# A change to a kernel

A Trainium2 kernel in raw Bass. Each change is traced through the code before it is run; then its result is given, and at the end why.

## The inputs

From the reference program:

~~~python
D_MODEL = 1024
BATCH = 1
SEQ = 256
DEPTH = 1
D_MIX = D_MODEL
MLA_HEADS = 8
MLA_NOPE = 64
MLA_ROPE = 32
MLA_V = 64
MLA_Q_RANK = 384
MLA_KV_RANK = 256
ROPE_BASE = 10000.0
MOBA_HEADS = 8
MOBA_HEAD_DIM = 64
MOBA_BLOCK = 256
MOBA_TOPK = 3
Q_BLOCK = 128
D_FF = 2816
FFN_RES = 0.5
EPS = 1e-6
NEG_INF = -1e30
IN_SPLITS = (MLA_Q_RANK, MLA_KV_RANK, MLA_ROPE,
             MOBA_HEADS * MOBA_HEAD_DIM, MOBA_HEADS * MOBA_HEAD_DIM, MOBA_HEADS * MOBA_HEAD_DIM)
D_IN = sum(IN_SPLITS)
D_CAT = MLA_HEADS * MLA_V + MOBA_HEADS * MOBA_HEAD_DIM
DEPTH_2 = 2
CHUNK = 64
N_MIXERS = 4
NORM_EPS = 1e-6
PLE_DIM = 256
SSD_D_INNER = 2 * D_MODEL
SSD_HEAD_DIM = 64
SSD_HEADS = SSD_D_INNER // SSD_HEAD_DIM
SSD_GROUPS = 4
SSD_HEADS_PER_GROUP = SSD_HEADS // SSD_GROUPS
SSD_STATE = 128
SSD_CONV = 4
SSD_CONV_DIM = SSD_D_INNER + 2 * SSD_GROUPS * SSD_STATE
SSD_IN_DIM = SSD_D_INNER + SSD_CONV_DIM + SSD_HEADS
RET_HEADS = 4
RET_QK_DIM = D_MODEL // RET_HEADS
DIFF_HEADS = 8
def setup_inputs(seed=0):
    out = dict(first_inputs(seed))
    for name, value in second_inputs(seed + 1).items():
        if name != "x":
            out[name + "_2"] = value
    return out
def setup_inputs(seed=0):
    import zlib
    import numpy as np
    out = dict(_drawn_inputs(seed))
    spreads = {}
    factors = {'ffn1_norm': 4.05,
     'mix_norm': 4.4,
     'mla_q_norm': 8.0,
     'mla_kv_norm': 8.0,
     'ffn2_norm': 5.013,
     'ffn_norm_2': 5.385,
     'ple_norm_2': 5.606,
     'ret_norm_2': 3.23}
    for name, (base, spread) in spreads.items():
        noise = np.random.default_rng([zlib.crc32(name.encode()), seed]).standard_normal(out[name].shape)
        drawn = base * np.exp(spread * noise) if base else spread * noise
        out[name] = __import__('jax').numpy.asarray(drawn.astype(out[name].dtype))
    for name, factor in factors.items():
        out[name] = (out[name] * factor).astype(out[name].dtype)
    return out
~~~

## The kernel

This version passes the check below. Parts that the changes do not touch are left out, as marked.

~~~python
from contextlib import ExitStack
import numpy as np
import concourse.bass as bass
from concourse import mybir
ALU = mybir.AluOpType
ACT = mybir.ActivationFunctionType
AX_X = mybir.AxisListType.X
F32 = mybir.dt.float32
F32R = mybir.dt.float32r
I32 = mybir.dt.int32
U32 = mybir.dt.uint32
P = 128
S = 256
NT = S // P
D = 1024
KD = D // P
# ... lines 17 to 19 left out
BANK = 512
FF = 2816
PAIRS = FF // (2 * P)
UNIT = 2048
RING = 4
HIGHS = 3
# ... lines 26 to 29 left out
LATENT = Q_RANK + KV_RANK + ROPE
# ... lines 31 to 36 left out
SSD_HEADS, SSD_GROUPS, SSD_P = 32, 4, 64
HEADS_OF_GROUP = SSD_HEADS // SSD_GROUPS
SSD_RING = 4
TURN_BANKS = ((0, 1, 6, 7, 2, 3, 4, 5), (4, 5, 6, 7, 0, 1, 2, 3))
# ... lines 41 to 43 left out
GROUP = DI // SSD_GROUPS
# ... lines 45 to 57 left out
PEER_HEADS, KEYS, TOPK = 8, 128, 16
SLOTS = 8
ROWS = NT * PEER_HEADS
DIAGS = 4
EARLY_HEADS = 2
EARLY_ROWS = 8
HEAD_AT = {2: 1, 3: 13, 4: 25, 5: 40, 6: 56, 7: 72}
# ... lines 65 to 70 stand in the diff
C_INV = C_MASKT + TRI
C_IOTA = C_INV + HALF
# ... lines 73 to 78 left out
(N_FFN1, N_MIX, N_FFN2, N_FINAL1, N_SSD, N_PEER0, N_PLE0, N_RET, N_PEER1, N_PLE1, N_FINAL) = range(11)
T_OF = {n: i for i, n in enumerate((N_FFN1, N_MIX, N_FFN2, N_SSD, N_PEER0, N_PLE0, N_RET, N_PEER1, N_PLE1))}
ROW_OF = {n: i for i, n in enumerate((N_FINAL1, N_PEER0, N_PEER1, N_FINAL))}
(E_FFN1, E_MIX, E_FFN2, E_SSD, E_RET) = range(5)
BUSY_BEFORE = {N_FFN1: 3, N_MIX: 3, N_FFN2: 3, N_SSD: 10}
# ... lines 84 to 92 stand in the diff
H_OF = {N_MIX: 1, N_FFN2: 2, N_FINAL1: 3, N_PEER0: 4, N_PLE0: 5, N_RET: 6, N_PEER1: 7, N_PLE1: 8, N_FINAL: 9}
U_FFN = 3 * PAIRS
U_MIX = 3 + 4 + 2 + 2 + 1 + 4
U_SSD = 1 + CONV_PAIRS + 8 + 8
U_PEER = 1 + 8
U_PLE = 4 + 1
U_RET = 8 + 8 + 8 + 8
A_FFN1 = 0
A_MIX = A_FFN1 + U_FFN
# ... lines 102 to 104 left out
A_PLE0 = A_PEER0 + U_PEER
A_RET = A_PLE0 + U_PLE
A_PEER1 = A_RET + U_RET
A_PLE1 = A_PEER1 + U_PEER
UNITS = A_PLE1 + U_PLE
WHOLE = (A_PEER0 + 1, A_PEER1 + 1)
# ... lines 111 to 116 stand in the diff
    c[:, C_ID:C_ID + P] = i == j
    c[:, C_TRI:C_TRI + P] = i <= j
# ... lines 119 to 141 left out
def build(nc, x, pos_row, pos_col, consts_d, ret_consts_d, vecs_d, gains_d, gain_cols_d, wide_d, units_d, conv_d, pt_d, uv0, uv1, out):
    with ExitStack() as ctx:
        def sb(name, shape, dt=F32):
            return ctx.enter_context(nc.sbuf_tensor(name, shape, dt))
        def sem(name):
            return ctx.enter_context(nc.semaphore(name))
# ... lines 148 to 151 left out
        bank = [ctx.enter_context(nc.psum_tensor(f"bank{i}", [P, BANK], F32)) for i in range(8)]
        h = sb("h", [P, NT, D])
        xn = sb("xn", [P, NT, D])
        xT = (sb("xT_hi", [P, KD, S], F32R),
              sb("xT_lo", [P, KD, S], F32R))
        lw, w_lo = twins("lw", [P, RING, UNIT])
        w_hi = sb("w_hi", [P, HIGHS, UNIT], F32R)
# ... lines 159 to 183 left out
        ARENA = 23808
        arena, arena_rounded = twins("arena", [P, ARENA])
# ... lines 186 to 198 left out
        at = [0]
# ... lines 200 to 222 left out
        at = [at_k]
# ... lines 224 to 227 left out
        at = [at_soft]
# ... lines 229 to 241 left out
        at = [0]
# ... lines 243 to 266 left out
        at = [0]
# ... lines 268 to 279 left out
        at = [0]
# ... lines 281 to 283 left out
        score = region(at, "score", ROWS + 1, 2 * KEYS)
# ... lines 285 to 288 left out
        q_rows = diag.rearrange("p (t e) c -> p t (e c)", t=NT)
        keys = wide[:, :].rearrange("p (r k) -> p r k", k=KEYS)
# ... lines 291 to 296 stand in the diff
        top_f = sb("top_f", [P, 2, TOPK])
        sel_s = sb("sel_s", [P, TOPK])
# ... lines 299 to 318 left out
        gain_loaded = [sem(f"gain_loaded{i}") for i in range(2)]
        wide_loaded = sem("wide_loaded")
# ... lines 321 to 328 stand in the diff
        stored = sem("stored")
        dve_order = sem("dve_order")
# ... lines 331 to 338 left out
        tile_dve = sem("tile_dve")
        first_tile = sem("first_tile")
        gate_first = sem("gate_first")
# ... lines 342 to 416 left out
        rv_act = sem("rv_act")
        rv_dve = sem("rv_dve")
# ... lines 419 to 444 left out
        pg_ready = sem("pg_ready")
# ... lines 446 to 450 left out
        def wait_h(eng, n, t):
            if n == N_FFN1:
                eng.wait_ge(x_loaded[t], 16)
            elif n == N_SSD:
                eng.wait_ge(normed, 2 * N_FINAL1 + t + 1)
            else:
                eng.wait_ge(h_ready, 2 * (H_OF[n] - 1) + t + 1)
# ... lines 458 to 460 left out
        def _(sp):
            def load_unit(u, slot, stored=0):
                sp.dma_start(lw[:, slot, :], units_d[u + stored]).then_inc(lw_loaded[slot], 16)
# ... lines 464 to 469 left out
            def load_units(first, end, stored=0):
                turns = (end - first) // RING
                if turns:
                    with sp.Fori(0, turns) as i:
                        for u in range(first, first + RING):
                            sp.wait_ge(lw_used, RING * i + (u - RING + 1))
                            load_unit(RING * i + u, u % RING, stored)
                for u in range(first + turns * RING, end):
                    sp.wait_ge(lw_used, u - RING + 1)
# ... lines 479 to 483 left out
            for layer, first in enumerate((A_PLE0 + 1, A_PLE1 + 1)):
# ... lines 485 to 495 left out
                sp.wait_ge(row_landed[SLOTS - 2], 16 * (layer + 1) * (ROWS * TOPK // SLOTS))
                loaded = first
            load_units(loaded, UNITS)
            for t in range(NT):
                sp.wait_ge(normed, 2 * N_FINAL + t + 1)
# ... lines 501 to 503 left out
        def _(pool):
            def gathers(layer):
                table = (uv0, uv1)[layer]
                done = layer * ROWS * TOPK
                def two_rows(pair):
                    for par in range(2):
                        if pair == 0 and par == 0:
                            pool.wait_ge(expert_early, layer + 1)
                        else:
                            pool.wait_ge(expert_ready, layer * (ROWS + 1) + 2 * pair + par + 1)
                        for k in range(TOPK):
                            if (pair, par, k) == (0, 0, EARLY_ROWS):
                                pool.wait_ge(expert_ready, layer * (ROWS + 1) + 1)
                            slot = k % SLOTS
                            pool.wait_ge(slot_free, done + SLOTS * layer + (2 * pair + par) * TOPK + k + 1)
# ... lines 519 to 523 left out
                for pair in range(ROWS // 2):
# ... lines 525 to 529 left out
            for t in range(NT):
                nc.gpsimd.tensor_tensor(
                    y[:, t, :].rearrange("p (h c) -> p h c", c=SSD_P), xs[:, t, :].rearrange("p (h c) -> p h c", c=SSD_P),
# ... lines 533 to 538 stand in the diff
        def peer_rows(rows):
            for pair in range(ROWS // 2):
                rows(2 * pair, 2 * TOPK * pair)
# ... lines 542 to 549 left out
        def _(act):
# ... lines 551 to 555 left out
            def copy(o, i):
                return nc.scalar.activation(o, i, ACT.Copy)
            units_split = [0]
# ... lines 559 to 572 stand in the diff
                        high_part(u)
                units_split[0] = max(units_split[0], min(last, UNITS))
            def multiplied(n, ahead=AHEAD):
                split(n + ahead)
                act.wait_ge(lw_used, n)
            def load_gain(n):
                act.dma_start(gain[:, ROW_OF[n] % 2, :], gains_d[ROW_OF[n]].partition_broadcast(P)).then_inc(gain_loaded[ROW_OF[n] % 2], 16)
            def square_root_table(i):
                nc.scalar.activation(warm[:, i:i + 1], ident[:, 0:1], ACT.Sqrt)
            def norm(n, ahead=0):
# ... lines 583 to 588 left out
                for t in range(NT):
# ... lines 590 to 592 left out
                    nc.scalar.activation(rt[:, t:t + 1], ss[:, t:t + 1], ACT.Sqrt, bias=eps, scale=1.0 / D).then_inc(root_ready, 1)
# ... lines 594 to 604 left out
            def sigmoid_table(i):
                nc.scalar.activation(warm[:, i:i + 1], ident[:, 0:1], ACT.Sigmoid)
            def root_tile(n, t):
# ... lines 608 to 610 left out
                nc.scalar.activation(rt[:, t:t + 1], ss[:, t:t + 1], ACT.Sqrt, bias=eps, scale=1.0 / D).then_inc(root_ready, 1)
            def high_tile(n, t, ks=range(KD)):
                for k in ks:
                    half, at = k // HALF_KD, k % HALF_KD
                    if at == 0:
                        act.wait_ge(tile_turned, 2 * TILE_NO[n, t] + half + 1)
                    ins = nc.scalar.activation(xT[0][:, k, t * P:(t + 1) * P], bank[TILE_BANKS[n][t][half]][:, at * P:(at + 1) * P],
                                               ACT.Identity, scale=gain_col[:, T_OF[n], k:k + 1])
                    if at == HALF_KD - 1:
                        ins.then_inc(tile_act, 1)
            def ffn(f):
                first = (A_FFN1, A_FFN2)[f]
                def silu(j, i=0):
                    act.wait_ge(lw_used, i * 12 + (first + (3 * j + 1 if j else 2)))
# ... lines 625 to 643 left out
            def attention():
                multiplied(A_MIX + 3)
                copy(u1[:, 0, 0:LATENT // 2], bank[0][:, 0:LATENT // 2])
                copy(u1[:, 0, LATENT // 2:], bank[1][:, 0:LATENT // 2]).then_inc(latent_act, 1)
                def mqk_copy(i):
                    multiplied(A_MIX + 3 + i + 1)
                    copy(mqkT[:, 2 * i:2 * i + 2, :], bank[4 + i][:, :].rearrange("p (k s) -> p k s", s=S)).then_inc(mqk_act, 1)
# ... lines 651 to 726 left out
            def ssd():
# ... lines 728 to 781 left out
                def silu(c):
                    act.wait_ge(z_ready, NT * (c + 1))
                    for t in range(NT):
                        part = z[:, t, c * BANK:(c + 1) * BANK]
# ... lines 786 to 813 left out
            def retention():
# ... lines 815 to 823 left out
                def silu(i):
                    for t in range(NT):
                        nc.scalar.activation(rgate[:, t, i * BANK:(i + 1) * BANK], bank[2 * (i % 2) + t][:, :], ACT.Silu).then_inc(rg_ready, 1)
# ... lines 827 to 837 left out
                act.wait_ge(lw_used, A_RET + 24)
                silu(RET_HEADS - 1)
                group_turn(1)
            def peer(layer):
                first = (A_PEER0, A_PEER1)[layer]
                def queries(i):
# ... lines 844 to 846 left out
                    copy(pqT[:, i % 2], bank[4 + i % 2][:, :].rearrange("p (k s) -> p k s", s=S)).then_inc(pq_act, 1)
                def scores(i):
                    act.wait_ge(score_done, 8 * layer + i + 1)
                    src = bank[6 + i % 2][:, :].rearrange("p (t k) -> p t k", t=NT)
                    for t in ((slice(0, NT),) if i < 7 else (slice(0, 1), slice(1, 2))):
                        dst = score[:, 0:ROWS, :].rearrange("p (t r) k -> p t r k", t=NT)[:, t, i, :]
                        copy(dst, src[:, t, :]).then_inc(score_act, 1)
                def softmax_exp(row):
                    act.wait_ge(sel_ready, row + (layer * (ROWS + 1) + 1))
                    nc.scalar.activation(exps[:, :], sel_s[:, :], ACT.Exp, bias=neg_top[:, 0:1],
                                         accum_out=exp_sum[:, 0:1]).then_inc(exp_ready, 1)
                def first_query(t):
                    if t == 0:
                        act.wait_ge(q_done, layer + 1)
                    else:
                        act.wait_ge(lw_used, first + 2)
                    copy(q_rows[:, t, :], bank[(0, 7)[t]][:, 0:2 * KEYS]).then_inc(q_copied, 1)
# ... lines 864 to 873 left out
                copy(score[:, PEER_HEADS, :], bank[6][:, 2 * KEYS:4 * KEYS]).then_inc(score_act, 1)
# ... lines 875 to 877 left out
                def beside(slot):
# ... lines 879 to 887 left out
                    if slot == PROJ_AT - 8:
                        split((A_PLE0, A_PLE1)[layer] + 1)
                        act.wait_ge(pt_loaded, 16 * (layer + 1))
                        copy(pT[0], pt_whole).then_inc(pT_high, 1)
# ... lines 892 to 895 left out
                def two_rows(row, slot):
                    for par in range(2):
                        for k in range(TOPK):
                            act.wait_ge(dot_done, (layer * ROWS + row + par) * TOPK + k + 1)
                            nc.scalar.activation(act_h[par][:, k:k + 1], hid[par][:, k:k + 1], ACT.Gelu).then_inc(gelu_done, 1)
                            beside(slot + par * TOPK + k)
                            if k == 7:
                                softmax_exp(row + par + 1)
                peer_rows(two_rows)
            def ple(layer):
                n, first = (N_PLE0, N_PLE1)[layer], (A_PLE0, A_PLE1)[layer] + 1
                def sigmoid(c, t):
                    if t == 0:
                        act.wait_ge(gate_first, 2 * layer + c + 1)
# ... lines 910 to 944 stand in the diff
            norm(N_FFN1, A_FFN1 + 1)
            act.dma_start(consts[:, C_FIRST:], consts_d[:, C_FIRST:]).then_inc(others_loaded, 16)
# ... lines 947 to 950 left out
            load_gain(N_FINAL1)
            load_gain(N_PEER0)
# ... lines 953 to 957 left out
            norm(N_FINAL1)
            norm(N_SSD)
# ... lines 960 to 966 stand in the diff
            ple(1)
        @block.vector
        def _(dve):
            n_dve = [0]
            V = nc.vector
            def link(ins):
                n_dve[0] += 1
# ... lines 974 to 991 stand in the diff
                    if u not in WHOLE:
                        low_part(u)
                units_split[0] = max(units_split[0], min(last, UNITS))
            def multiplied(n):
                split(n + AHEAD)
                dve.wait_ge(lw_used, n)
# ... lines 998 to 1000 left out
            def norm(n, ahead=0):
# ... lines 1002 to 1011 left out
                                               ALU.mult, ALU.mult).then_inc(normed, 1)
                if n != N_FFN1:
# ... lines 1014 to 1020 stand in the diff
                            split(ahead)
                        dve.wait_ge(xT_act, 4 * WHOLE_NO[n] + b + 1)
                        for e in range(2):
                            k = 2 * b + e
                            ins = V.scalar_tensor_tensor(xT[1][:, k, :], bank[TURN_BANK + b][:, e * S:(e + 1) * S], gain_col[:, T_OF[n], k:k + 1],
                                                         xT[0][:, k, :].bitcast(F32), ALU.mult, ALU.subtract)
                        ins.then_inc(xT_dve, 1)
            def scale_tile(n, t):
                dve.wait_ge(root_ready, NT * n + t + 1)
                link(V.reciprocal(rs[:, t:t + 1], rt[:, t:t + 1]))
                if n == N_FINAL:
                    if t == 0:
                        wait_gain(dve, n)
                    V.scalar_tensor_tensor(xn[:, t, :], h[:, t, :], rs[:, t:t + 1], gain[:, ROW_OF[n] % 2, :],
                                           ALU.mult, ALU.mult).then_inc(normed, 1)
                else:
                    V.tensor_scalar(xn[:, t, :], h[:, t, :], rs[:, t:t + 1], None, ALU.mult).then_inc(normed, 1)
            def low_tile(n, t, ks=range(KD)):
                for k in ks:
                    half, at = k // HALF_KD, k % HALF_KD
                    if at == 0:
                        dve.wait_ge(tile_act, 2 * TILE_NO[n, t] + half + 1)
                    ins = V.scalar_tensor_tensor(xT[1][:, k, t * P:(t + 1) * P], bank[TILE_BANKS[n][t][half]][:, at * P:(at + 1) * P],
                                                 gain_col[:, T_OF[n], k:k + 1], xT[0][:, k, t * P:(t + 1) * P].bitcast(F32),
                                                 ALU.mult, ALU.subtract)
                    if at == HALF_KD - 1:
                        ins.then_inc(tile_dve, 1)
# ... lines 1048 to 1050 left out
            def add_to_h(sources, scale=None, last=True):
                for i, (b, t, c) in enumerate(sources):
                    part = h[:, t, c:c + BANK]
# ... lines 1054 to 1065 left out
            def ffn(f):
                first = (A_FFN1, A_FFN2)[f]
                def hidden(j, i=0):
# ... lines 1069 to 1078 left out
                    V.tensor_tensor(hT[1][:, j % 2], h_full[:, :, :], hT[0][:, j % 2].bitcast(F32), ALU.subtract).then_inc(hT_ready, 1)
# ... lines 1080 to 1211 left out
            def group_norm(m, g, src, gate):
# ... lines 1213 to 1216 left out
                for t in range(NT):
                    part = src[:, t, g * GROUP:(g + 1) * GROUP]
# ... lines 1219 to 1252 left out
            def ssd():
# ... lines 1254 to 1270 left out
                def cums():
# ... lines 1272 to 1274 left out
                    both, low = slice(0, 2 * SSD_HEADS), slice(SSD_HEADS, 2 * SSD_HEADS)
# ... lines 1276 to 1306 left out
                def carry(g):
                    part = slice(g * GROUP, (g + 1) * GROUP)
# ... lines 1309 to 1314 left out
                def gate_y(g, tiles=range(NT)):
# ... lines 1316 to 1319 left out
                    for t in tiles:
                        part = y[:, t, g * GROUP:(g + 1) * GROUP]
# ... lines 1322 to 1376 left out
            def peer(layer):
# ... lines 1378 to 1382 left out
                def sums(of, n):
                    half = n // EARLY_ROWS
# ... lines 1385 to 1491 left out
                def weigh(row, par):
                    dve.wait_ge(exp_ready, row + (layer * (ROWS + 1) + 1))
                    V.reciprocal(exp_inv[:, :], exp_sum[:, :]).then_inc(top_order, 1)
                    dve.wait_ge(top_order, order(row, 27))
                    V.tensor_scalar(weight[par][:, :], exps[:, :], exp_inv[:, 0:1], None, ALU.mult).then_inc(top_order, 1)
                def picked(row, n):
                    dve.wait_ge(top_order, order(row, n))
                def spread(s, par, k):
                    dve.wait_ge(gelu_done, s + (layer * ROWS * TOPK + 1))
                    dve.wait_ge(slot_free, s + (layer * ROWS * TOPK + SLOTS * (layer + 1) - DIAGS + 1))
                    V.tensor_scalar(diag[:, k % DIAGS, :], ident, act_h[par][:, k:k + 1], weight[par][:, k:k + 1],
                                    ALU.mult, ALU.mult).then_inc(diag_ready, 1)
# ... lines 1504 to 1509 left out
                def beside(slot):
# ... lines 1511 to 1515 left out
                    if slot == PROJ_AT - 5:
                        dve.wait_ge(pT_high, layer + 1)
                        V.tensor_tensor(pT[1], pt_whole, pT[0].bitcast(F32), ALU.subtract).then_inc(pT_low, 1)
# ... lines 1519 to 1526 left out
                def add_tile(tile):
                    dve.wait_ge(slot_free, (layer + 1) * SLOTS + (layer * NT + tile + 1) * PEER_HEADS * TOPK)
                    add_to_h([(2 * tile + c, tile, c * BANK) for c in range(2)])
                def two_rows(first, slots):
                    tile = first // PEER_HEADS
                    for par in range(2):
                        row = first + par
                        ahead = pick(row + 1, 1 - par)
                        n, start = None, SECOND_FROM if row == 0 else 0
                        for k in range(TOPK):
# ... lines 1537 to 1549 stand in the diff
                                n = next(ahead, None) if k >= start else None
                            if k == 10:
                                weigh(row + 1, 1 - par)
# ... lines 1553 to 1588 stand in the diff
            norm(N_MIX)
            attention()
# ... lines 1591 to 1601 left out
        def _(pe):
            unit = [0]
# ... lines 1604 to 1606 left out
            def next_unit(u=None, i=0):
                if u is None:
                    while unit[0] in WHOLE:
# ... lines 1610 to 1621 stand in the diff
                return mm(o, lhsT[1], rhs[0], False, stop, **more)
            def arrived(k):
                if arriving[0] and k % 2 == 0:
                    pe.wait_ge(arriving[0][0], arriving[0][1] + k // 2 + 1)
            def both(parts, *at):
                return [a[at] for a in parts]
            def stay_busy(b, products):
                for _ in range(products):
                    mm(bank[b][:, 0:S], zeros, consts[:, 0:S], True, True)
# ... lines 1631 to 1645 left out
            def turn_tile(n, t):
                pe.wait_ge(normed, NT * n + t + 1)
                for half in range(2):
                    for at in range(HALF_KD):
                        k = half * HALF_KD + at
                        ins = nc.tensor.transpose(bank[TILE_BANKS[n][t][half]][:, at * P:(at + 1) * P], xn[:, t, k * P:(k + 1) * P], ident)
                    ins.then_inc(tile_turned, 1)
            ALL = slice(None)
# ... lines 1654 to 1656 left out
            def turned_steps(outs, src, u=None, i=0, units_left=None):
                w = [a.rearrange("p (k n) -> p k n", k=KD) for a in next_unit(u, i)]
                for e in range(2):
                    if e == 1 and units_left is not None:
                        pe.wait_ge(lw_used, units_left)
                    for k in range(KD):
# ... lines 1663 to 1665 left out
                        if (e, k) == (1, KD - 1):
                            arriving[0] = None
                            ins.then_inc(lw_used, 1)
# ... lines 1669 to 1671 left out
            def rows(*layer):
                for _ in row_steps(*layer):
                    pass
            def row_steps(outs, src, kts, width, by_tile=False):
                K, at_k = sum(kts), 0
                for n in kts:
                    w = [a[:, 0:n * width].rearrange("p (k n) -> p k n", n=width) for a in next_unit()]
                    if by_tile and at_k + n == K:
                        for o, t, a, b in outs:
# ... lines 1681 to 1685 left out
                            ins.then_inc((first_tile, lw_used)[t], 1)
                        yield
                        break
                    for k in range(n):
                        arrived(at_k + k)
                        for o, t, a, b in outs:
                            ins = product(o, both(src, ALL, at_k + k, slice(t * P, (t + 1) * P)), both(w, ALL, k, slice(a, b)),
                                          at_k + k == 0, at_k + k == K - 1)
                        if k == n - 1:
                            ins.then_inc(lw_used, 1)
# ... lines 1696 to 1717 stand in the diff
                    for g in range(2):
                        w = [a.rearrange("p (k n) -> p k n", k=KD) for a in next_unit(u + g, i)]
                        whole, halved = [range(KD)], [range(KD // 2), range(KD // 2, KD)]
                        for part, ft in ((part, ft) for part in (halved if (u, g) == (A_FFN1, 0) and j == 0 else whole) for ft in range(2)):
                            for k in part:
# ... lines 1723 to 1729 stand in the diff
                        ins.then_inc(lw_used, 1)
                def down(u, j, i=0):
                    w = [a.rearrange("p (e n) -> p e n", e=2) for a in next_unit(u, i)]
                    pe.wait_ge(hT_ready, i * 4 + (PAIRS * f + j + 1))
                    for t, ft in ([(t, ft) for ft in range(2) for t in range(NT)] if j < PAIRS - 1 else
                                  [(t, ft) for t in range(NT) for ft in range(2)]):
                        for c in range(2):
                            ins = product(bank[4 + 2 * t + c][:, :], both(hT, ALL, j % 2, ft, slice(t * P, (t + 1) * P)),
# ... lines 1738 to 1740 left out
                    ins.then_inc(lw_used, 1)
# ... lines 1742 to 1749 left out
            def attention():
                half = LATENT // 2
# ... lines 1752 to 1853 left out
            def group_out(m, src, srcT):
# ... lines 1855 to 1878 left out
                outs = [bank[TURN_BANKS[m][2 + t]][:, :] for t in range(NT)]
# ... lines 1880 to 1900 left out
            def ssd():
# ... lines 1902 to 1987 left out
                    if i >= SSD_LAG:
                        outputs(i - SSD_LAG)
# ... lines 1990 to 2005 stand in the diff
                    turned_pair(halves(bank[i % 4]), xT)
                pe.wait_ge(rotated, 8)
                pe.wait_ge(rv_act, 4)
                pe.wait_ge(rv_dve, 4)
# ... lines 2010 to 2037 left out
            def peer(layer):
# ... lines 2039 to 2051 left out
                def first_query(t):
                    for k in range(KD):
                        if k % HALF_KD == 0:
                            pe.wait_ge(tile_dve, 2 * TILE_NO[n, t] + k // HALF_KD + 1)
# ... lines 2056 to 2059 left out
                    else:
                        ins.then_inc(lw_used, 2)
# ... lines 2062 to 2072 left out
                for b in range(4):
                    mm(bank[b][:, :], zeros, consts[:, 0:BANK], True, True).then_inc(slot_free, SLOTS // 4)
# ... lines 2075 to 2079 left out
                def projection():
# ... lines 2081 to 2083 left out
                    for c in range(2):
                        for t in range(NT):
                            for k in range(2):
                                ins = product(bank[4 + 2 * c + t][:, :], both(pT, ALL, k, slice(t * P, (t + 1) * P)),
                                              both(w, ALL, k, slice(c * BANK, (c + 1) * BANK)), k == 0, k == 1)
                                if (c, t, k) == (1, 1, 1):
                                    ins.then_inc(lw_used, 1)
# ... lines 2091 to 2107 left out
                def two_rows(row, slots):
                    tile = row // PEER_HEADS
                    for par in range(2):
                        for k in range(TOPK):
                            pe.wait_ge(diag_ready, (layer * ROWS + row + par) * TOPK + k + 1)
                            for c in range(2):
                                ins = mm(bank[2 * tile + c][:, :], diag[:, k % DIAGS, :], rows_uv[:, k % SLOTS, D + c * BANK:D + (c + 1) * BANK],
                                         False, True, skip_group_check=True)
                            ins.then_inc(slot_free, 1)
# ... lines 2117 to 2126 stand in the diff
            norm(N_MIX)
            attention()
# ... lines 2129 to 2133 left out
            ple(N_PLE0)
# ... lines 2135 to 2137 left out
def blocks(w, first, last, step, kts):
    k_tiles = np.asarray(w).reshape(-1, P, w.shape[-1])
    for a in range(first, last, step):
        k = 0
        for n in kts:
            part = k_tiles[k:k + n, :, a:a + step].transpose(1, 0, 2).reshape(P, -1)
# ... lines 2144 to 2214 left out
~~~

## The check

Each version is built for the chip and then run in the instruction-level simulator with its race detector on. The run must end, and the outputs must be finite and agree with the reference within bounds. A version can fail by a data race, a semaphore race, a deadlock, NaN or inf, wrong values, a read of memory that it has not written, or a refusal by the build. The simulator fills memory that was never written with NaN and refuses most reads of bytes that still belong to an earlier tile. The race detector takes semaphore waits and drains, with what follows from them, as order. Queue order serves between TensorE's matmuls and transposes, except in the row-tile case below; on another engine it does not order a compute instruction's write after an earlier compute instruction's read, whatever the distance. It also counts as data races, when nothing orders them, two engines on one PSUM bank and 32-partition quadrant, reads included; two matmuls from different row tiles of one tiling mode into one bank and quadrant; and two Pool instructions in which different Q7 cores both read or both write the same 16 partitions, the cores being counted from each operand's start partition. A wait on an engine's compute instruction covers its earlier compute instructions. Most reads of SBUF or PSUM bytes last written under another tensor's name are refused, padding included.

## Change 1, to the kernel above

~~~diff
--- before.py
+++ after.py
@@ -65,6 +65,7 @@
 HEAD_SLOTS = KD
 PROJ_AT, PROJ_SLOTS = 92, 8
 SECOND_FROM = 2
+AT_ONCE = 12
 C_ID, C_EPS, C_FIRST = 0, 128, 132
 C_TRI, C_STRI, C_MASK = C_FIRST, C_FIRST + 128, C_FIRST + 256
 C_MASKT = C_MASK + TRI
@@ -84,9 +85,11 @@
 WHOLE_NO = {n: i for i, n in enumerate(BUSY_BEFORE)}
 TURN_BANK = 4
 TILE_NO = {(n, t): NT * i + t for i, n in enumerate((N_PEER0, N_PLE0, N_RET, N_PEER1, N_PLE1)) for t in range(NT)}
-TILE_BANKS = {N_PEER0: ((2, 3), (4, 5)), N_PEER1: ((2, 3), (4, 5)), N_PLE0: ((0, 1), (2, 3)), N_RET: ((4, 6), (5, 7)), N_PLE1: ((0, 1), (2, 3))}
+TILE_BANKS = {N_PEER0: ((2, 3), (4, 5)), N_PEER1: ((2, 3), (4, 5)), N_PLE0: ((0, 1), (1, 3)), N_RET: ((4, 6), (5, 7)), N_PLE1: ((0, 1), (1, 3))}
 HALF_KD = KD // 2
 TURN_FIRST = 9
+GATE_TURN, NEXT_TURN = 12, 9
+RET_TURN = 9
 ADD_AT = PEER_HEADS * TOPK + 3
 SQUARE_AT, SCALE_AT, TURN_AT, HIGH_AT = ADD_AT + 4, ADD_AT + 8, ADD_AT + 11, ADD_AT + 12
 LOW_AT = HIGH_AT + HALF_KD
@@ -111,6 +114,11 @@
 LOADS = {u: sum(v not in WHOLE for v in range(u % RING, u + 1, RING)) for u in range(UNITS)}
 SPLIT_UNITS = [u for u in range(UNITS) if u not in WHOLE]
 SPLIT_NO = {u: i for i, u in enumerate(SPLIT_UNITS)}
+ASIDE = (A_PLE0 + 4, A_PLE1 + 4)
+HIGH_UNITS = [u for u in SPLIT_UNITS if u not in ASIDE]
+HIGH_NO = {u: i for i, u in enumerate(HIGH_UNITS)}
+HALVED = (A_FFN1, *range(A_PLE0 + 1, A_PLE0 + 5), A_RET, *range(A_PLE1 + 1, A_PLE1 + 5))
+HALVED_NO = {u: i for i, u in enumerate(HALVED)}
 def shape_constants():
     c = np.zeros((P, C_END), np.float32)
     i, j = np.arange(P)[:, None], np.arange(P)[None, :]
@@ -291,6 +299,9 @@
         at = [0]
         ple_gate = region(at, "ple_gate", NT, D)
         ple_mul = region(at, "ple_mul", NT, D)
+        hi_aside = arena_rounded[:, (SLOTS - 2) * 2 * D:(SLOTS - 1) * 2 * D]
+        def high_of(u):
+            return hi_aside if u in ASIDE else w_hi[:, HIGH_NO[u] % HIGHS, :]
         pt_whole = vecs[:, 0:2 * S].rearrange("p (k s) -> p k s", s=S)
         top_v = sb("top_v", [P, 2, TOPK])
         top_i = sb("top_i", [P, 2, TOPK], U32)
@@ -321,8 +332,8 @@
         lw_loaded = [sem(f"lw_loaded{i}") for i in range(RING)]
         lw_used = sem("lw_used")
         warm_set = sem("warm_set")
-        first_hi = sem("first_hi")
-        first_lo = sem("first_lo")
+        half_hi = sem("half_hi")
+        half_lo = sem("half_lo")
         hi_ready = sem("hi_ready")
         lo_ready = sem("lo_ready")
         ret_loaded = sem("ret_loaded")
@@ -533,6 +544,7 @@
                     vecs[:, V_SKIP:V_SKIP + SSD_HEADS].unsqueeze(2).to_broadcast([P, SSD_HEADS, SSD_P]),
                     ALU.mult).then_inc(skip_ready, 1)
             gathers(0)
+            pool.wait_ge(lw_used, A_PLE0 + 2)
             nc.gpsimd.dma_start(wide[:, :], wide_d[1].partition_broadcast(P)).then_inc(wide_loaded, 16)
             gathers(1)
             pool.wait_ge(gather_turn, 2 * ROWS * TOPK)
@@ -559,14 +571,14 @@
             def high_part(u, i=0):
                 no = SPLIT_NO[u]
                 act.wait_ge(lw_loaded[u % RING], i * (12 // RING * 16) + 16 * LOADS[u])
-                if no >= HIGHS:
-                    act.wait_ge(lw_used, i * 12 + (SPLIT_UNITS[no - HIGHS] + 1))
-                if u == A_FFN1 and i == 0:
+                if u not in ASIDE and no >= HIGHS:
+                    act.wait_ge(lw_used, i * 12 + (HIGH_UNITS[HIGH_NO[u] - HIGHS] + 1))
+                if u in HALVED and i == 0:
                     half = UNIT // 2
-                    copy(w_hi[:, 0, 0:half], lw[:, 0, 0:half]).then_inc(first_hi, 1)
-                    copy(w_hi[:, 0, half:], lw[:, 0, half:]).then_inc(hi_ready, 1)
+                    copy(high_of(u)[:, 0:half], lw[:, u % RING, 0:half]).then_inc(half_hi, 1)
+                    copy(high_of(u)[:, half:], lw[:, u % RING, half:]).then_inc(hi_ready, 1)
                     return
-                copy(w_hi[:, no % HIGHS, :], lw[:, u % RING, :]).then_inc(hi_ready, 1)
+                copy(high_of(u), lw[:, u % RING, :]).then_inc(hi_ready, 1)
             def split(last):
                 for u in range(units_split[0], min(last, UNITS)):
                     if u not in WHOLE:
@@ -910,35 +922,35 @@
                     else:
                         act.wait_ge(lw_used, first + 2 * (c + 1))
                     nc.scalar.activation(ple_gate[:, t, c * BANK:(c + 1) * BANK], bank[2 * c + t][:, :], ACT.Sigmoid).then_inc(pg_ready, 1)
-                split(first + 1)
+                split(first + 2)
                 square_root_table(n)
+                split(first + 3)
                 root_tile(n, 1)
-                split(first + 2)
+                split(first + 4)
                 high_tile(n, 1)
-                split(first + 3)
-                sigmoid_table(layer)
                 if layer == 0:
                     act.wait_ge(slot_free, ROWS * TOPK + SLOTS)
                     act.dma_start(ret_consts[:, :], ret_consts_d).then_inc(ret_loaded, 16)
+                    load_gain(N_FINAL)
+                sigmoid_table(layer)
                 sigmoid(0, 0)
-                split(first + 4)
-                sigmoid(0, 1)
                 sigmoid(1, 0)
                 following = (N_RET, N_FINAL)[layer]
                 square_root_table(following)
-                split(A_RET + 1 if layer == 0 else UNITS)
                 root_tile(following, 0)
+                if layer == 0:
+                    high_tile(N_RET, 0)
                 sigmoid_table(layer)
+                sigmoid(0, 1)
+                if layer == 0:
+                    split(A_RET + 2)
                 sigmoid(1, 1)
+                square_root_table(following)
                 if layer == 0:
-                    high_tile(N_RET, 0, range(HALF_KD))
-                    split(A_RET + 2)
-                    high_tile(N_RET, 0, range(HALF_KD, KD))
-                    square_root_table(N_RET)
                     root_tile(N_RET, 1)
+                    split(A_RET + 3)
                     high_tile(N_RET, 1)
                 else:
-                    square_root_table(n)
                     root_tile(N_FINAL, 1)
             act.dma_start(consts[:, 0:C_FIRST], consts_d[:, 0:C_FIRST]).then_inc(consts_loaded, 16)
             act.dma_start(gain_col[:, :, :], gain_cols_d).then_inc(gain_col_loaded, 16)
@@ -960,7 +972,6 @@
             load_gain(N_PEER1)
             ssd()
             peer(0)
-            load_gain(N_FINAL)
             ple(0)
             retention()
             peer(1)
@@ -974,18 +985,20 @@
                 ins.then_inc(dve_order, 1)
                 dve.wait_ge(dve_order, n_dve[0])
             units_split = [0]
-            def first_low(half):
-                dve.wait_ge((first_hi, hi_ready)[half], 1)
+            def low_half(u, half):
+                dve.wait_ge((half_hi, hi_ready)[half], (HALVED_NO[u], SPLIT_NO[u])[half] + 1)
                 part = slice(half * (UNIT // 2), (half + 1) * (UNIT // 2))
-                V.tensor_tensor(w_lo[:, 0, part], lw[:, 0, part], w_hi[:, 0, part].bitcast(F32),
-                                ALU.subtract).then_inc((first_lo, lo_ready)[half], 1)
+                V.tensor_tensor(w_lo[:, u % RING, part], lw[:, u % RING, part], high_of(u)[:, part].bitcast(F32),
+                                ALU.subtract).then_inc((half_lo, lo_ready)[half], 1)
             def low_part(u, i=0):
                 no = SPLIT_NO[u]
-                if u == A_FFN1 and i == 0:
-                    first_low(1)
+                if u in HALVED and i == 0:
+                    if u != A_FFN1:
+                        low_half(u, 0)
+                    low_half(u, 1)
                     return
                 dve.wait_ge(hi_ready, i * 12 + (no + 1))
-                V.tensor_tensor(w_lo[:, u % RING, :], lw[:, u % RING, :], w_hi[:, no % HIGHS, :].bitcast(F32),
+                V.tensor_tensor(w_lo[:, u % RING, :], lw[:, u % RING, :], high_of(u).bitcast(F32),
                                 ALU.subtract).then_inc(lo_ready, 1)
             def split(last):
                 for u in range(units_split[0], min(last, UNITS)):
@@ -1014,7 +1027,7 @@
                     split(ahead)
                 if n in T_OF:
                     if n == N_FFN1:
-                        first_low(0)
+                        low_half(A_FFN1, 0)
                         dve.wait_ge(gain_col_loaded, 16)
                     for b in range(4):
                         if n == N_FFN1 and b == 2:
@@ -1537,13 +1550,17 @@
                             slot = k % SLOTS
                             if tile == 0 and k == start:
                                 dve.wait_ge(score_act, 9 * layer + row + 2)
+                            at_once = row == ROWS - 1 and k > AT_ONCE
+                            if at_once:
+                                assert n is None
+                                spread(row * TOPK + k - 1, par, k - 1)
                             dve.wait_ge(row_landed[slot], 16 * (layer * ROWS * 2 + 2 * row + k // SLOTS + 1))
                             if n is not None:
                                 picked(row + 1, n)
                             V.scalar_tensor_tensor(rows_uv[:, slot, 0:D], rows_uv[:, slot, 0:D], 1.0, xn[:, tile, :], ALU.mult, ALU.mult,
                                                    accum_out=hid[par][:, k:k + 1]).then_inc(dot_done, 1)
                             n = next(ahead, None) if k >= start else None
-                            if k >= 1:
+                            if k >= 1 and not at_once:
                                 if n is not None:
                                     picked(row + 1, n)
                                 spread(row * TOPK + k - 1, par, k - 1)
@@ -1553,36 +1570,35 @@
                             beside(slots + par * TOPK + k)
                         spread(row * TOPK + TOPK - 1, par, TOPK - 1)
                 peer_rows(two_rows)
+                split((A_PLE0, A_PLE1)[layer] + 3)
                 add_tile(1)
             def ple(layer):
                 n, first = (N_PLE0, N_PLE1)[layer], (A_PLE0, A_PLE1)[layer] + 1
                 def gated(c, t):
                     part = slice(c * BANK, (c + 1) * BANK)
-                    dve.wait_ge(pg_ready, 4 * layer + 2 * c + t + 1)
+                    dve.wait_ge(pg_ready, 4 * layer + 2 * t + c + 1)
                     link(V.tensor_tensor(ple_mul[:, t, part], bank[4 + 2 * c + t][:, :], ple_gate[:, t, part], ALU.mult))
                     ins = V.tensor_tensor(h[:, t, part], h[:, t, part], ple_mul[:, t, part], ALU.add)
                     if c == 1:
                         ins.then_inc(h_ready, 1)
-                split(first + 1)
+                split(first + 3)
                 scale_tile(n, 1)
-                split(first + 2)
+                split(first + 4)
                 low_tile(n, 1)
-                split(first + 3)
                 gated(0, 0)
-                split(first + 4)
+                gated(1, 0)
+                following = (N_RET, N_FINAL)[layer]
+                scale_tile(following, 0)
+                if layer == 0:
+                    low_tile(N_RET, 0)
                 gated(0, 1)
-                gated(1, 0)
-                split(A_RET + 1 if layer == 0 else UNITS)
-                scale_tile((N_RET, N_FINAL)[layer], 0)
+                if layer == 0:
+                    split(A_RET + 2)
                 gated(1, 1)
+                scale_tile(following, 1)
                 if layer == 0:
-                    low_tile(N_RET, 0, range(HALF_KD))
-                    split(A_RET + 2)
-                    low_tile(N_RET, 0, range(HALF_KD, KD))
-                    scale_tile(N_RET, 1)
+                    split(A_RET + 3)
                     low_tile(N_RET, 1)
-                else:
-                    scale_tile(N_FINAL, 1)
             V.memset(warm[:, :], 1.0).then_inc(warm_set, 1)
             norm(N_FFN1, A_FFN1 + 1)
             ffn(0)
@@ -1610,12 +1626,14 @@
                         unit[0] += 1
                     u = unit[0]
                     unit[0] += 1
-                no = SPLIT_NO[u]
-                if u == A_FFN1 and i == 0:
-                    pe.wait_ge(first_lo, 1)
+                if u in HALVED and i == 0:
+                    pe.wait_ge(half_lo, HALVED_NO[u] + 1)
                 else:
-                    pe.wait_ge(lo_ready, i * 12 + (no + 1))
-                return w_hi[:, no % HIGHS, :], w_lo[:, u % RING, :]
+                    pe.wait_ge(lo_ready, i * 12 + (SPLIT_NO[u] + 1))
+                return high_of(u), w_lo[:, u % RING, :]
+            def second_half(u):
+                if u in HALVED:
+                    pe.wait_ge(lo_ready, SPLIT_NO[u] + 1)
             def product(o, lhsT, rhs, start, stop, **more):
                 mm(o, lhsT[0], rhs[0], start, False, **more)
                 mm(o, lhsT[0], rhs[1], False, False, **more)
@@ -1696,22 +1714,6 @@
                         yield
                     at_k += n
                 arriving[0] = None
-            def rows_by_tile(n, outs, first_done, turn_at=None):
-                w = []
-                for t in range(NT):
-                    for k in range(KD):
-                        half, at = k // HALF_KD, k % HALF_KD
-                        if (t, k) == (0, turn_at):
-                            turn_tile(n, 1)
-                        if at == 0:
-                            pe.wait_ge(tile_dve, 2 * TILE_NO[n, t] + half + 1)
-                            if t == 0:
-                                w.append([a.rearrange("p (k n) -> p k n", n=BANK) for a in next_unit()])
-                        ins = product(outs[t], both(xT, ALL, k, slice(t * P, (t + 1) * P)), both(w[half], ALL, at, ALL), k == 0, k == KD - 1)
-                        if t == 0 and k == KD - 1 and first_done:
-                            ins.then_inc(first_done, 1)
-                        if t == 1 and at == HALF_KD - 1:
-                            ins.then_inc(lw_used, 1)
             def ffn(f):
                 first = (A_FFN1, A_FFN2)[f]
                 def gate_up(u, j, i=0):
@@ -1723,7 +1725,7 @@
                                 if ft == 0:
                                     arrived(k)
                                 if (u, j, g, ft, k) == (A_FFN1, 0, 0, 0, KD // 2):
-                                    pe.wait_ge(lo_ready, 1)
+                                    second_half(u)
                                 ins = product(bank[2 * (j % 2) + ft][:, g * S:(g + 1) * S], both(w, ALL, k, slice(ft * P, (ft + 1) * P)),
                                               both(xT, ALL, k, ALL), k == 0, k == KD - 1)
                         arriving[0] = None
@@ -1990,16 +1992,31 @@
                 assert next(gate_steps, None) is None
                 group_out(0, y, yT)
             def retention():
-                turn_tile(N_RET, 0)
-                for c in range(4):
-                    if c >= 2:
-                        pe.wait_ge(rv_act, c - 1)
-                        pe.wait_ge(rv_dve, c - 1)
-                    out = [bank[4 + 2 * (c % 2) + t][:, :] for t in range(NT)]
-                    if c == 0:
-                        rows_by_tile(N_RET, out, None, turn_at=KD - 2)
-                    else:
-                        rows([(out[t], t, 0, BANK) for t in range(NT)], xT, (4, 4), BANK)
+                w = []
+                for t in range(NT):
+                    for j in range(KD + HALF_KD):
+                        c, k, at = j // KD, j % KD, j % HALF_KD
+                        if (t, j) == (0, RET_TURN):
+                            turn_tile(N_RET, 1)
+                        if c == 0 and at == 0:
+                            pe.wait_ge(tile_dve, 2 * TILE_NO[N_RET, t] + k // HALF_KD + 1)
+                        if t == 0 and at == 0:
+                            w.append([a.rearrange("p (k n) -> p k n", n=BANK) for a in next_unit()])
+                        if t == 0 and at == HALF_KD // 2:
+                            second_half(unit[0] - 1)
+                        ins = product(bank[4 + 2 * c + t][:, :], both(xT, ALL, k, slice(t * P, (t + 1) * P)), both(w[j // HALF_KD], ALL, at, ALL),
+                                      k == 0, k == KD - 1)
+                        if t == 1 and at == HALF_KD - 1:
+                            ins.then_inc(lw_used, 1)
+                w = [a.rearrange("p (k n) -> p k n", n=BANK) for a in next_unit()]
+                for k in range(HALF_KD, KD):
+                    for t in range(NT):
+                        ins = product(bank[6 + t][:, :], both(xT, ALL, k, slice(t * P, (t + 1) * P)), both(w, ALL, k - HALF_KD, ALL), False, k == KD - 1)
+                ins.then_inc(lw_used, 1)
+                for c in range(2, 4):
+                    pe.wait_ge(rv_act, c - 1)
+                    pe.wait_ge(rv_dve, c - 1)
+                    rows([(bank[4 + 2 * (c % 2) + t][:, :], t, 0, BANK) for t in range(NT)], xT, (4, 4), BANK)
                 for i in range(8):
                     if i >= 4:
                         pe.wait_ge(rotated, i - 3)
@@ -2117,10 +2134,28 @@
                             beside(slots + par * TOPK + k)
                 peer_rows(two_rows)
             def ple(n):
-                pe.wait_ge(tile_dve, 2 * TILE_NO[n, 0] + 2)
-                stay_busy(0, 6)
-                for c in range(2):
-                    rows_by_tile(n, [bank[2 * c + t][:, :] for t in range(NT)], gate_first, turn_at=HALF_KD if c == 0 else None)
+                w = []
+                for t in range(NT):
+                    for j in range(2 * KD):
+                        c, k, at = j // KD, j % KD, j % HALF_KD
+                        if (t, j) == (0, GATE_TURN):
+                            turn_tile(n, 1)
+                        if (t, j) == (0, KD):
+                            wait_h(pe, n, 1)
+                        if (t, j) == (1, NEXT_TURN) and n == N_PLE0:
+                            turn_tile(N_RET, 0)
+                        if c == 0 and at == 0:
+                            pe.wait_ge(tile_dve, 2 * TILE_NO[n, t] + k // HALF_KD + 1)
+                        if t == 0 and at == 0:
+                            w.append([a.rearrange("p (k n) -> p k n", n=BANK) for a in next_unit()])
+                        if t == 0 and at == HALF_KD // 2:
+                            second_half(unit[0] - 1)
+                        ins = product(bank[2 * c + t][:, :], both(xT, ALL, k, slice(t * P, (t + 1) * P)), both(w[j // HALF_KD], ALL, at, ALL),
+                                      k == 0, k == KD - 1)
+                        if t == 0 and k == KD - 1:
+                            ins.then_inc(gate_first, 1)
+                        if t == 1 and at == HALF_KD - 1:
+                            ins.then_inc(lw_used, 1)
             pe.wait_ge(consts_loaded, 16)
             norm(N_FFN1)
             ffn(0)
~~~

### Trace

1. The hunks, in order.
- Constants: `AT_ONCE`. `TILE_BANKS` for both PLE norms moves tile 1 from banks (2,3) to (1,3). `GATE_TURN`, `NEXT_TURN` and `RET_TURN` are added.
- `ASIDE`, `HIGH_UNITS`, `HALVED`: each layer's last PLE unit leaves the three-slot `w_hi` ring for `hi_aside`, arena columns 12288 to 14335.
- `half_hi`/`half_lo` replace `first_hi`/`first_lo`.
- Pool waits on `lw_used` before the second `wide` load.
- ACT: `high_part`, the order in `ple`, and a moved `load_gain(N_FINAL)`.
- DVE: `low_half`, `at_once` in `two_rows`, an early `split`, a new order in `ple`.
- PE: `next_unit`, `second_half`, the removal of `rows_by_tile`, new loops in `retention` and `ple`.

2. Half semaphores. Is each threshold met by exactly one increment? `HALVED` ascends: A_FFN1 is 0, A_PLE0+1..+4 are 1..4, A_RET is 5, A_PLE1+1..+4 are 6..9. ACT adds one to `half_hi` and one to `hi_ready` per such unit, in unit order. DVE waits for `HALVED_NO+1`, then `SPLIT_NO+1`. For A_FFN1 the first half comes from `norm` and `low_part` skips it, so nothing is counted twice. PE waits on `half_lo`, then `second_half` on `lo_ready`. With n=512 a unit holds four k; columns 0..1023 are at 0 and 1, and the second wait stands at `at == HALF_KD // 2` = 2. The counts agree.

3. High ring. Units A_PLE0+1..+3 take three consecutive slots; +4 is aside. +3 waits for A_PLE0's release (`lw_used` ≥ A_PLE0+1), which the projection gives inside `peer`. A_RET reuses +1's slot and waits for A_PLE0+2; A_RET+1 waits for A_PLE0+3; A_RET+2 waits for A_PLE0+4. Before A_PLE0+4, `HIGH_NO` equals `SPLIT_NO`, so the FFN loops keep their slots. The `lw` ring of four holds all four gate units, each released at t=1. Nothing is overwritten early.

4. `hi_aside`. Can ACT write it while PE or DVE still use a gathered row there? If rows lie at arena offset 0, as the slice implies, this is slot 6. The write is in `split(first + 4)`, after `root_tile(n, 1)`. That squares h tile 1, which `add_tile(1)` makes after waiting for every `slot_free` of the layer, and DVE's dots precede it. The wait inside `root_tile` (lines 608 to 610) is left out, but DVE's h write for tile 1 must be ordered before it already. `ple_gate` and `ple_mul` occupy 0 to 4095, disjoint. The ACT write and the later reads by DVE and PE use one name, `arena_rounded`. Where `ret_consts` lies is left out, so its disjointness cannot be shown from the print. Retention's results come from matmuls issued after PE's last use of the aside unit.

5. PE `ple`, t=0. j=0 waits for `tile_dve` half 0, so bank 0 has been read by ACT and DVE. j=4 waits for half 1, so bank 1 is free. The removed wait for both halves (before `stay_busy`) is thus split, not lost. j=8 starts bank 2: do peer's sums still sit there? `wait_h(pe, n, 1)` asks `h_ready` ≥ 10 for PLE0, after `add_tile(1)` read banks 2 and 3. j=12 turns tile 1 into banks 1 and 3, both free by then. The open group in bank 2 has another zero region.

6. t=1. j=0 writes bank 1 after half 0 of tile 1 is read, j=4 waits for half 1, and j=8 starts bank 3. `sigmoid(0,0)` and `sigmoid(1,0)` read banks 0 and 2 after `gate_first` while PE is at 1 or 3. `sigmoid(0,1)` waits for `lw_used` ≥ A_PLE0+3, given at t=1 j=7, when bank 1 is done and PE goes to bank 3. No bank is shared.

7. Gate order. `pg_ready` now rises (0,0), (1,0), (0,1), (1,1), and `4*layer + 2*t + c + 1` gives 1, 2, 3, 4. Each tile's `h_ready` comes at c=1, after its c=0 add. Tile order is kept.

8. `turn_tile(N_RET, 0)` at (1,9) writes banks 4 and 6, and waits for `normed` 15. DVE gives that after `gated(0,0)` and `gated(1,0)`, the readers of those banks. `high_tile(N_RET, 0)` overwrites xT tile 0: is PE still multiplying it? All t=0 products precede the transposes, matmuls complete in program order, and ACT waits for `tile_turned`. DVE follows by `tile_act`.

9. Cycles in `ple`? DVE's early `split` wants +1 and +2, which ACT makes in `split(first + 2)` before it waits for tile 1. Then `add_tile(1)`, ACT +3, root, +4; DVE scales, splits +4; PE turns; `high_tile`, `low_tile`; PE t=1. ACT then needs only `gate_first`, DVE needs `pg_ready` 2, and PE gets `normed` 15. A_RET and A_RET+1 need releases from t=1 j=3 and j=7, which PE reaches before the turn at j=9. No ring of waits closes.

10. `retention`. t=0 uses banks 4 and 6, and its j=4 wait clears bank 6 before j=8. Unit A_RET+2 at j=8 waits for `split(A_RET + 3)`, which depends on `gated(1,1)` and roots, not on further PE work. j=9 turns tile 1 into 5 and 7 after `gated` (0,1) and (1,1). t=1 repeats on 5 and 7. The remainder uses `start` False with k=4..7 into 6 and 7, whose groups began at j=8, and nothing else writes those banks between. Units release at j=3, 7, 11 and then A_RET+3, in order, so `lw_used` keeps its meaning; A_RET+3's high slot waits for A_RET, released at t=1 j=3, before PE asks for it.

11. `at_once`, row 15: k=12 spreads 11; k=13, 14, 15 spread 12, 13, 14 before their dots; the tail spreads 15. Each is spread once. Spread 12 needs gelu 12, which needs dot 12, already issued. `assert n is None` depends on how often `pick` yields, left out; `weigh` at k=10 needs the selection finished, which suggests an exhausted generator.

12. Pool's `lw_used` ≥ A_PLE0+2 needs nothing that Pool gives later, since `gathers(0)` is done. `load_gain(N_FINAL)` fills gain slot 1, PEER0's, later than before and after the `slot_free` wait. Layer 1 ends at `split(first + 4)` = UNITS.

13. Weighing. No fault follows from the printed lines. The riskiest new access is ACT's write to `hi_aside`, closed by `add_tile(1)`'s `slot_free` wait through `root_tile(n, 1)`; next is tile 1's bank 1, closed by the `tile_dve` wait at j=4. The hidden `ret_consts` place and the assert leave some doubt. The forecast is a pass.

Verdict before the run: it passes the check (chance of passing: 79 in 100).

### Result

The version passed the check. It also gave the right result on a Trainium2 chip.

## Why change 1 passed

A near version deadlocked:

~~~text
DeadlockException: Deadlock detected!
simulate(): machine quiescent with 64 timeline(s) still parked — deadlock:
  core 0 I-16872: parked on SemWait { wait: SyncWait { sync_type: semaphore, id: 129, ant_name: Some("normed"), wait_mode: sem_ge_imm, wait_value: Some(15), wait_reg: None }, receive_overhead_ns: 29 }
  core 0 I-16889:
~~~

From that version to this one:

~~~diff
--- before.py
+++ after.py
@@ -1577,5 +1577,5 @@
                 def gated(c, t):
                     part = slice(c * BANK, (c + 1) * BANK)
-                    dve.wait_ge(pg_ready, 4 * layer + 2 * c + t + 1)
+                    dve.wait_ge(pg_ready, 4 * layer + 2 * t + c + 1)
                     link(V.tensor_tensor(ple_mul[:, t, part], bank[4 + 2 * c + t][:, :], ple_gate[:, t, part], ALU.mult))
                     ins = V.tensor_tensor(h[:, t, part], h[:, t, part], ple_mul[:, t, part], ALU.add)
~~~

The most fragile place is the DVE's gate order. ACT now runs `sigmoid(0, 0)`, `sigmoid(1, 0)`, `root_tile(following, 0)`, then `sigmoid(0, 1)`. In layer 0, `pg_ready` is therefore 2 after tile 0's two halves, and `4 * layer + 2 * t + c + 1` makes `gated(1, 0)` wait for exactly 2. That call's `h_ready` increment completes tile 0, so root, `scale_tile` and the PE's `turn_tile(N_RET, 0)` can follow.

With `2 * c + t`, `gated(1, 0)` waits for 3, the increment of `sigmoid(0, 1)`. ACT reaches that only after `root_tile(N_RET, 0)`, which very likely waits for `h_ready` 11 (its lines are left out). Even without that wait, `high_tile(N_RET, 0)` stands in between and waits for the PE's transposes. These need `normed` 15, which is `NT * 7 + 0 + 1`, from the `scale_tile` behind `gated(1, 0)`. The message's `normed` ≥ 15 is that value; the instruction is likely the PE's turn, a victim of the ring. The second parked wait is not printed.

In the kernel before the change, the old threshold matched ACT's old order: (0,0), (0,1), (1,0), (1,1). The rule comes from the code: a counting semaphore's thresholds must follow the producer's order of increments.

The trace in hindsight. Steps 7 and 9 decided it: thresholds 1, 2, 3, 4 in ACT's new order, and "DVE needs `pg_ready` 2".

Step 6 is false in "while PE is at 1 or 3". `sigmoid(0, 0)` waits for `gate_first` 1, given at t=0 j=7, so PE may still be filling bank 2; bank 0 is free all the same.

Step 9 is incomplete: "ACT then needs only `gate_first`" holds for the two tile-0 sigmoids alone. `high_tile(N_RET, 0)` waits for `tile_turned` and `sigmoid(0, 1)` for `lw_used`; the ring in the near version runs through this stretch.

Step 4 rested on left-out lines for `root_tile` and `ret_consts`, step 11 on a guess about `pick`. The pass settles, for this run, the place of `ret_consts` and the assert.

To carry over. When a producer's increments on one counting semaphore are reordered, recompute every consumer's threshold from the new order, and check that no threshold counts an increment which itself depends on what the consumer does after that wait.
